# A change to a kernel

A Trainium2 kernel in raw Bass. Each change is traced through the code before it is run; then its result is given, and at the end why.

## The inputs

From the reference program:

~~~python
D_MODEL = 1024
BATCH = 1
SEQ = 2048
DEPTH = 1
DEC_BATCH = 8
DEC_SEQ = 1
PAST_LEN = 16384
PAGE_SIZE = 128
N_HEADS = 8
N_KV_HEADS = 2
HEAD_DIM = 64
Q_GROUP = N_HEADS // N_KV_HEADS
ATTN_DIM = N_HEADS * HEAD_DIM
KV_DIM = N_KV_HEADS * HEAD_DIM
WINDOW = 128
ATTN_BLOCK = WINDOW
ROPE_THETA = 10000.0
ATTN_SCALE = HEAD_DIM ** -0.5
CONV_CH = D_MODEL - ATTN_DIM
CONV_WIDTH = 31
MIX_DIM = ATTN_DIM + CONV_CH
IN_DIM = ATTN_DIM + 2 * KV_DIM + 2 * CONV_CH
N_GROUPS = 4
EXPERTS_PER_GROUP = 8
N_EXPERTS = N_GROUPS * EXPERTS_PER_GROUP
TOP_K_IN_GROUP = 2
D_FF_EXPERT = 256
DISPATCH_BLOCK = 128
LN_EPS = 1e-5
NEG_INF = -1e30
ALPHA = (2.0 * DEPTH) ** 0.25
BETA = (8.0 * DEPTH) ** -0.25
kernel_name = "hymba_swa_sink_conformer_hiermoe_step"
_drawn_inputs = setup_inputs
def setup_inputs(seed: int = 0) -> dict:
    key = jax.random.key(seed)
    ks = jax.random.split(key, 24)
    def nrm(k, shape, scale):
        return jax.random.normal(k, shape, jnp.float32) * scale
    col_scale = jnp.ones((IN_DIM,), jnp.float32).at[ATTN_DIM + KV_DIM:ATTN_DIM + 2 * KV_DIM].set(BETA)
    return {
        "x_prompt": nrm(ks[0], (BATCH, SEQ, D_MODEL), 1.0),
        "x_sample": nrm(ks[1], (DEC_BATCH, DEC_SEQ, D_MODEL), 1.0),
        "cache_k": nrm(ks[2], (DEPTH, DEC_BATCH, WINDOW, N_KV_HEADS, HEAD_DIM), 1.0),
        "cache_v": nrm(ks[3], (DEPTH, DEC_BATCH, WINDOW, N_KV_HEADS, HEAD_DIM), 0.5),
        "state_conv": nrm(ks[4], (DEPTH, DEC_BATCH, CONV_WIDTH - 1, CONV_CH), 0.5),
        "w_in": nrm(ks[5], (DEPTH, D_MODEL, IN_DIM), D_MODEL ** -0.5) * col_scale,
        "b_in": nrm(ks[6], (DEPTH, IN_DIM), 0.02),
        "sinks": nrm(ks[7], (DEPTH, N_HEADS), 1.0),
        "conv_w": nrm(ks[8], (DEPTH, CONV_WIDTH, CONV_CH), CONV_WIDTH ** -0.5),
        "conv_b": nrm(ks[9], (DEPTH, CONV_CH), 0.02),
        "ln_conv_g": 1.0 + nrm(ks[10], (DEPTH, CONV_CH), 0.05),
        "ln_conv_b": nrm(ks[11], (DEPTH, CONV_CH), 0.02),
        "w_out": nrm(ks[12], (DEPTH, MIX_DIM, D_MODEL), MIX_DIM ** -0.5) * BETA,
        "b_out": nrm(ks[13], (DEPTH, D_MODEL), 0.02),
        "ln1_g": 1.0 + nrm(ks[14], (DEPTH, D_MODEL), 0.05),
        "ln1_b": nrm(ks[15], (DEPTH, D_MODEL), 0.02),
        "w_router_group": nrm(ks[16], (DEPTH, D_MODEL, N_GROUPS), D_MODEL ** -0.5),
        "w_router_expert": nrm(ks[17], (DEPTH, D_MODEL, N_GROUPS, EXPERTS_PER_GROUP), D_MODEL ** -0.5),
        "w1": nrm(ks[18], (DEPTH, N_EXPERTS, D_MODEL, D_FF_EXPERT), D_MODEL ** -0.5),
        "w3": nrm(ks[19], (DEPTH, N_EXPERTS, D_MODEL, D_FF_EXPERT), D_MODEL ** -0.5),
        "w2": nrm(ks[20], (DEPTH, N_EXPERTS, D_FF_EXPERT, D_MODEL), D_FF_EXPERT ** -0.5) * BETA,
        "ln2_g": 1.0 + nrm(ks[21], (DEPTH, D_MODEL), 0.05),
        "ln2_b": nrm(ks[22], (DEPTH, D_MODEL), 0.02),
    }
def setup_inputs(seed=0):
    import zlib
    import numpy as np
    out = dict(_drawn_inputs(seed))
    spreads = {}
    factors = {'sinks': 59.807,
     'conv_b': 4.322,
     'ln_conv_g': 3.164,
     'ln_conv_b': 7.161,
     'ln2_b': 2.834,
     'b_out': 3.217}
    for name, (base, spread) in spreads.items():
        noise = np.random.default_rng([zlib.crc32(name.encode()), seed]).standard_normal(out[name].shape)
        drawn = base * np.exp(spread * noise) if base else spread * noise
        out[name] = __import__('jax').numpy.asarray(drawn.astype(out[name].dtype))
    for name, factor in factors.items():
        out[name] = (out[name] * factor).astype(out[name].dtype)
    return out
~~~

## The kernel

This version passes the check below. Parts that the changes do not touch are left out, as marked.

~~~python
from contextlib import ExitStack
import numpy as np
import concourse.bass as bass
from concourse import mybir
F32 = mybir.dt.float32
I32 = mybir.dt.int32
U32 = mybir.dt.uint32
ALU = mybir.AluOpType
ACT = mybir.ActivationFunctionType
AX = mybir.AxisListType.X
P = 128
D = 1024
SEQ = 2048
DEC = 8
HEADS, KVH, HD = 8, 2, 64
# ... lines 16 to 23 left out
NG, EPG = 4, 8
NE = NG * EPG
FF = 256
# ... lines 27 to 32 left out
KD = D // P
CC = CH // P
NT = SEQ // P
TOK = SEQ + DEC
PAIRS = 2 * TOK
U = P // 2
NU = (PAIRS + NE * U - 2) // U
NB = -(-NU // 2)
RING = 3
WR = 4
WCOLS = 2 * KD * FF + 2 * D
# ... lines 44 to 46 left out
MAXC = -(-TOK // P)
NBT = 2 * NB
assert NBT <= P
UN = 6
CAP = MAXC * P
# ... lines 52 to 123 left out
def after(eng, sem, tile, per=1):
    if isinstance(tile, int) and tile < 0:
        return
    eng.wait_ge(sem, (tile + 1) * per)
# ... lines 128 to 139 left out
def layer(nc, a, o, scratch):
    with ExitStack() as ctx:
        s = {n: ctx.enter_context(nc.semaphore(n)) for n in SEMS}
        def sb(name, cols, dt=F32, rows=P):
            return ctx.enter_context(nc.sbuf_tensor(name, [rows, cols], dt))
# ... lines 145 to 147 left out
        h_dram, acc_dram, slots_dram, u_dram, conv_dram, at_dram = scratch
# ... lines 149 to 155 left out
        wmem = big[:, 8192:32768]
        assert WR * WCOLS <= 32768 - 8192
        w_up = view(big[:, 0:2 * KD * FF], m=2, k=KD, f=FF).rearrange("p m k f -> p k m f")
# ... lines 159 to 164 left out
        ln_g, ln_b, bx = (lnx[:, D * i:D * (i + 1)] for i in range(3))
# ... lines 166 to 170 left out
        counts = sb("counts", NE)
        slot_v = [sb(f"slot_v{i}", 4) for i in range(2)]
        slot_i = [sb(f"slot_i{i}", 2, I32) for i in range(2)]
# ... lines 174 to 178 left out
        def take(cols):
            at = used[0]
# ... lines 181 to 223 left out
        NROW = DEC * (TAPS - 1) // 2
# ... lines 225 to 229 left out
        lst, lmv, lrs, lve = sm[:, 72:84], sm[:, 84:86], sm[:, 86:87], sm[:, 87:88]
# ... lines 231 to 233 left out
        e2s = [sm[:, 126:128], sm[:, 128:130]]
        g2s, r2s = sm[:, 130:132], sm[:, 132:134]
        route = sb("route", 5 * NE)
        le, ohs, rk, ttr_out = (route[:, NE * i:NE * (i + 1)] for i in range(4))
        oh1 = [sm[:, 134:134 + NE], sm[:, 166:166 + NE]]
        oh2 = [sm[:, 198:198 + NE], route[:, 4 * NE:5 * NE]]
# ... lines 240 to 243 left out
        M0 = ctx.enter_context(nc.psum_tensor("M0", [P, 512], F32))
# ... lines 245 to 257 left out
        tab = view(sb("tab", 2 * UN)[:, :], j=UN, w=2)
# ... lines 259 to 262 left out
        nblk_i = sb("nblk_i", 1, I32)
# ... lines 264 to 266 left out
        block_i = sb("block_i", 3 * NBT + 4 * UN, I32)
# ... lines 268 to 279 left out
        OUT_IN = [NT] + list(range(NT))
# ... lines 281 to 285 left out
        def rows_of(tile):
            return DEC if tile == NT else P
        def set_bank(half, i):
            at = (i % KVH) * 4 * P + (i // KVH) * 2 * P
            return (bank_S, bank_T)[half][:, at:at + 2 * P]
        def rows_at(tile, side):
            at = side * HD if tile == NT else 0
# ... lines 293 to 299 left out
        def _(sp):
# ... lines 301 to 307 left out
            def load_w_conv(piece, k0, k1):
                src = a["w_conv"].rearrange("p (k n) -> p k n", k=KD)[:, k0:k1, :]
                sp.dma_start(w_conv[:, k0:k1, :], src).then_inc(s[f"wc_in{piece}"], 16)
# ... lines 311 to 330 left out
            sp.dma_start(slots_dram, a["slots"]).then_inc(s["slots_in"], 16)
# ... lines 332 to 335 left out
            for src, dst in (("cache_k", "new_k_sample"), ("cache_v", "new_v_sample")):
                sp.dma_start(o[dst][:, 0:WIN - 1, :], a[src][:, 1:WIN, :]).then_inc(s["s_kc"], 16)
# ... lines 338 to 355 left out
            def load_matrix(i, q, m):
                e, at = i * WR + q, q * WCOLS + 2 * D * m
                k = 2 if m == 2 else KD
                if not isinstance(e, int):
                    sp.wait_ge(s["eids_ok"], 1)
                if not isinstance(e, int) or e:
                    sp.wait_ge(s[f"w{m}_ld"], e * 16)
                src = a[("w1", "w3", "w2")[m]][bass.ds(q * EPG + i, 1)].rearrange("e (p k) n -> (e p) (k n)", k=k)
                sp.dma_start(wmem[:, at:at + 2 * D], src).then_inc(s[f"w{m}_ld"], 16)
# ... lines 365 to 384 left out
            def load_x(c):
                tile = OUT_IN[c]
                after(sp, s["o1_ev"], c - 2)
                if tile == NT:
                    for half in range(2):
                        cols = slice(512 * half, 512 * (half + 1))
# ... lines 391 to 393 left out
            def store_h(c):
                tile = OUT_IN[c]
                n = rows_of(tile)
                after(sp, s["h_ok"], c)
                sp.dma_start(h_dram[P * tile:P * tile + n, :], r[c % 2][0:n, :]).then_inc(s[f"h_out{c % 2}"], 16)
                sp.dma_start(acc_dram[P * tile:P * tile + n, :], r[c % 2][0:n, :]).then_inc(s[f"h_out{c % 2}"], 16)
            for step in range(STEPS):
# ... lines 401 to 424 left out
                if step == 3:
                    sp.dma_start(ln_g, a["ln1_g"].partition_broadcast(P)).then_inc(s["ln1_in"], 16)
                    sp.wait_ge(s["pe_sB"], 1)
                    sp.dma_start(ln_b, a["ln1_b"].partition_broadcast(P)).then_inc(s["ln1_in"], 16)
                if CHUNKS - 1 in CHUNK_OF[step]:
                    sp.wait_ge(s["cv_ev"], CHUNKS)
                    dst = conv_dram.rearrange("(w i) (c h p) -> c h i w p", i=32, c=2, h=2)
                    for part, (lo, hi) in enumerate(((0, 16), (16, WINS))):
                        for h in range(2):
                            for c in range(2):
                                at = h * 64 + c * 32
                                sp.dma_start(dst[c, h][:, lo:hi, :], conv_sb[at:at + 32, lo:hi, :]).then_inc(s[f"cvd_st{part}"], 16)
                        if part == 0:
# ... lines 438 to 459 left out
                if c + 2 <= NT:
                    if c >= 1:
                        load_attn(c + 2)
                    load_x(c + 2)
                if 1 <= c <= 3 * (WR - 1):
                    if c == 4:
                        sp.wait_ge(s["cvd_st1"], 64)
                    load_matrix(0, 1 + (c - 1) // 3, (c - 1) % 3)
# ... lines 468 to 474 stand in the diff
                sp.wait_ge(s["eids_ok"], 1)
                sp.wait_ge(s["pe_dn"], done)
                load(i, q)
            with sp.Fori(1, NE // WR) as i:
                for q in range(WR):
                    replace(i, q)
            sp.wait_ge(s["y_out"], 16 * n_blocks)
            for t in range(NT + 1):
                n = rows_of(t)
                sp.dma_start(out_t[0:n, t], acc_dram[t * P:t * P + n, :]).then_inc(s[f"c_in{group_of(t)}"], 16)
            for t in range(NT + 1):
                n = rows_of(t)
# ... lines 487 to 493 left out
        def _(pe):
            mm, tr = nc.tensor.matmul, nc.tensor.transpose
            def conv_in(i):
                lhs, n = xT_of(i), rows_of(CONV_IN[i])
# ... lines 498 to 507 left out
            def project_in(dst, load, c0, c1, sem):
                lhs, n = xT_of(load), rows_of(LOADS[load])
# ... lines 510 to 532 left out
            def flip(bank, sm_h, sem):
                for i in range(4):
                    for w in range(2):
                        at = (2 * i + w) * P
                        last = tr(bank[:, at:at + P], sm_h[:, i, w * P:(w + 1) * P], ident)
                last.then_inc(sem, 1)
            def values(t, half, pt):
                pt4 = pt.rearrange("p (g kv) w t -> p g kv w t", kv=KVH)
                for w in range(2):
                    key_tile = t if w == t % 2 else t - 1
                    for kv in range(KVH):
                        last = mm(M0[kv * HD:(kv + 1) * HD, half * 2 * P:(half + 1) * 2 * P],
# ... lines 545 to 547 left out
            def conv_part(chunk, part):
                if part == 0:
# ... lines 550 to 554 left out
                for slot in range(4 * part, 4 * part + 4):
# ... lines 556 to 560 left out
                if part == 1:
                    last.then_inc(s["pe_cv"], 1)
            def sample_piece(step):
                if step == 1:
# ... lines 565 to 575 left out
                    for c in range(CC):
                        for i in range(2):
                            at = (c // 2) * 512 + (c % 2) * 2 * NROW + i * NROW
# ... lines 579 to 590 left out
                elif step == 3:
                    pe.wait_ge(s["sA_ev"], 2)
                    tr(M0[0:64, 128:256], sT, ident).then_inc(s["pe_sC"], 1)
                elif step == 4:
                    pe.wait_ge(s["s_p"], 1)
                    tr(M0[:, 128:192], Ps, ident[0:64, 0:64]).then_inc(s["pe_sD"], 1)
# ... lines 597 to 652 left out
            def rank(c):
                n = rows_of(OUT_IN[c])
                after(pe, s["oh_ok"], c)
                after(pe, s["rk_ev"], c - 1)
                mm(M0[0:n, 64:64 + NE], C["before"][0:n, 0:n], ohs[0:n, :], start=True, stop=True)
                mm(M0[:, 64 + NE:64 + 2 * NE], C["ones"][0:n, :], ohs[0:n, :], start=True, stop=True).then_inc(s["pe_rk"], 1)
# ... lines 659 to 730 left out
            for c in range(1, NT + 3):
                if 2 <= c <= NT:
                    project_out(c, 0, "pe_o0")
                if c + 1 <= NT:
                    turn_z(c + 1)
                if 0 <= c - 2:
                    if c == 2:
                        after(pe, s["at_ev"], NT - 1)
# ... lines 739 to 748 stand in the diff
                          start=True, stop=True)
                if q == 0:
                    last.then_inc(s["pe_dn"], 1)
            last.then_inc(s["pe_tab"], 1)
            pe.wait_ge(s["eids_ok"], 1)
            n_blocks = pe.value_load(nblk_i[0:1, :], min_val=PAIRS // P + 1, max_val=NB)
            def turn(b, j, i):
                pe.wait_ge(s[f"xg_in{j}"], 16 * (i + 1))
# ... lines 757 to 760 left out
            def weights_at(b):
                return pe.value_load(block_i[0:1, bass.ds(2 * b + NBT, 1)], min_val=0, max_val=(WR - 1) * WCOLS)
            def up(b, j, i):
                loaded = pe.value_load(block_i[0:1, bass.ds(2 * b, 1)], min_val=16, max_val=16 * NE)
                off = weights_at(b)
# ... lines 766 to 768 left out
                after(pe, s["g_ok"], b - RING)
                both = wmem[:, bass.ds(off, 2 * KD * FF)].rearrange("p (m k f) -> p k m f", m=2, k=KD)
                lower, upper = (UP[j][h * U:(h + 1) * U, :].rearrange("p (m f) -> p m f", m=2) for h in range(2))
                for k in range(KD):
                    if k % (KD // 2) == 0:
                        after(pe, s[f"wu{k // (KD // 2)}_ok"], b)
                    mm(lower, xgT[:, k, 0:U], both[:, k], start=(k == 0), stop=(k == KD - 1))
                    last = mm(upper, xgT[:, k, U:P], w_up[:, k], start=(k == 0), stop=(k == KD - 1))
                    if k == KD // 2 - 1:
                        last.then_inc(s["pe_mid"], 1)
                last.then_inc(s["pe_up"], 1)
            def turn_g(b):
                after(pe, s["g_ok"], b)
                after(pe, s["gT_ev"], b - 1)
                for k in range(2):
                    last = tr(M0[:, k * P:(k + 1) * P], gu[:, k::2], ident)
                last.then_inc(s["pe_gT"], 1)
            def down(b):
                loaded = pe.value_load(block_i[0:1, bass.ds(2 * b, 1)], min_val=16, max_val=16 * NE)
                off = weights_at(b)
# ... lines 789 to 793 left out
                for half in range(2):
                    cols = slice(half * 512, (half + 1) * 512)
                    for k in range(2):
                        mm(bank_S[0:U, cols], gT[:, k, 0:U], wmem[:, bass.ds(off + 2 * KD * FF + k * D + half * 512, 512)],
                           start=(k == 0), stop=(k == 1))
                        last = mm(bank_S[U:P, cols], gT[:, k, U:P], w_dn[:, k, cols], start=(k == 0), stop=(k == 1))
                last.then_inc(s["pe_dn"], 1)
            turn(0, 0, 0)
            for b in range(RING):
# ... lines 803 to 805 left out
                turn(b + 1, (b + 1) % RING, (b + 1) // RING)
                if b:
                    down(b - 1)
            with pe.Fori(1, NB // RING) as i:
                for j in range(RING):
                    b = i * RING + j
                    with pe.If(b < n_blocks):
                        up(b, j, i)
                    with pe.If(b - 1 < n_blocks):
                        turn_g(b - 1)
                    with pe.If(b + 1 < n_blocks):
                        turn(b + 1, (j + 1) % RING, i + (j + 1) // RING)
                    with pe.If(b - 1 < n_blocks):
                        down(b - 1)
            with pe.If(NB - 1 < n_blocks):
                turn_g(NB - 1)
                down(NB - 1)
        @block.scalar
        def _(act):
            fn = nc.scalar.activation
            for dst, src in ((b_conv, a["b_in"][:, QKV:].partition_broadcast(P)),
                             (b_qkv, a["b_in"][:, 0:QKV].partition_broadcast(P)), (cw.rearrange("p c j -> p (c j)"), a["cw"]),
                             (nsink[:, :], a["sinks_set"].partition_broadcast(P)), (wr[:, :], a["wr"])):
                act.dma_start(dst, src).then_inc(s["params_in"], 16)
# ... lines 830 to 832 left out
            for i, tile in enumerate(CONV_IN):
                n = rows_of(tile)
                after(act, s["c_ev"], i)
                fn(cgb[i % 2][0:n, :], cgb[i % 2][0:n, :], ACT.Sigmoid).then_inc(s["sig_ok"], 1)
            def exps(smx, c0, sem_in, sem_out, t):
# ... lines 838 to 841 left out
                fn(es[:, c0:c0 + G], dd[:, c0:c0 + G], ACT.Exp).then_inc(sem_out, 1)
            def sample_piece(step):
                if step == 1:
                    act.wait_ge(s["pe_sA"], 1)
                    for c in range(CC):
                        at = (c // 2) * 512 + (c % 2) * 2 * NROW
                        fn(ext[:, c, :, 0:TAPS - 1], bank_S[:, at:at + 2 * NROW].rearrange("p (b j) -> p b j", b=DEC), ACT.Copy)
                    fn(ext[:, :, :, TAPS - 1], view(M0[:, 64:96], c=CC, b=DEC), ACT.Copy)
                    fn(KsT[:, :, 0:WIN - 1], T8[:, :, 0:WIN - 1], ACT.Copy)
                    fn(KsT[:, :, WIN - 1], M0[:, 96:96 + DEC], ACT.Copy)
                    fn(qTs.rearrange("p g b -> p (g b)"), M0[:, 0:32], ACT.Copy).then_inc(s["sA_ev"], 1)
                elif step == 2:
                    act.wait_ge(s["pe_sB"], 1)
                    sT4 = view(sT, b=DEC, kv=KVH, g=G)
                    for kv, bank in enumerate((M0[:, 0:DEC * G], bank_T[:, 0:DEC * G])):
                        last = fn(sT4[:, :, kv, :], view(bank, b=DEC, g=G), ACT.Copy)
                    last.then_inc(s["sA_ev"], 1)
                elif step == 3:
                    act.wait_ge(s["sm_ok"], 1)
                    fn(Ps, M0[0:64, 128:256], ACT.Exp, bias=s_nm, scale=SCALE, accum_out=s_rs)
                    fn(s_es, s_dd, ACT.Exp).then_inc(s["s_exp"], 1)
                elif step == 4:
                    act.wait_ge(s["pe_sD"], 1)
                    fn(PTs, M0[:, 128:192], ACT.Copy).then_inc(s["sD_ev"], 1)
                elif step == 5:
                    act.wait_ge(s["pe_sF"], 1)
                    o_v = M0[:, 256:256 + 64].rearrange("p (b kv g) -> p kv g b", b=DEC, kv=KVH)
                    fn(mix_sT[0:HD, 0:G], o_v[0:HD, 0], ACT.Copy)
                    fn(mix_sT[HD:P, 0:G], o_v[HD:P, 1], ACT.Copy).then_inc(s["s_fin"], 1)
                elif step == 6:
                    act.wait_ge(s["pe_sN"], 1)
                    fn(cn[0][0:DEC, :], M0[0:DEC, :], ACT.Copy).then_inc(s["sN_ev"], 1)
            def normal_conv(c):
                n = rows_of(OUT_IN[c])
                after(act, s["cnm_ok"], c)
                after(act, s["pe_z"], c - 2)
                fn(z[c % 2][0:n, :], cn[c % 2][0:n, :], ACT.Identity, bias=cnm[c % 2][0:n, :],
                   scale=crs[c % 2][0:n, :]).then_inc(s["z_ev"], 1)
            def swish_conv(c):
                n = rows_of(OUT_IN[c])
                after(act, s["zl_ok"], c)
                fn(zsig[:, :, 0:n], zlin[:, :, 0:n], ACT.Sigmoid).then_inc(s["zs_ok"], 1)
            def scale_h(c):
                n = rows_of(OUT_IN[c])
                after(act, s["dg_ok"], c)
                after(act, s["lrs_ok"], c)
                fn(r[c % 2][0:n, :], r[c % 2][0:n, :], ACT.Copy, scale=lrs[0:n, :]).then_inc(s["lz_ok"], 1)
            def gate_exps(c):
                n = rows_of(OUT_IN[c])
                after(act, s["ro_nm"], c)
                fn(eg4[0:n, :], lg8[0:n, 0:NG], ACT.Exp, bias=ngm[0:n, :], scale=1.0, accum_out=gsum[0:n, :]).then_inc(s["ro_e1"], 1)
                after(act, s["ro_d"], c)
                fn(re2[0:n, :], rd[0:n, :], ACT.Exp).then_inc(s["ro_e2"], 1)
            def turned_h(c):
                n = rows_of(OUT_IN[c])
                after(act, s["pe_hT"], c)
                after(act, s["pe_ro"], c - 1)
                fn(hT[:, :, 0:n], T8[:, :, 0:n], ACT.Copy).then_inc(s["hT_ev"], 1)
            for step in range(STEPS):
                t = step - 2
                S, VB = 0 <= t < NT, 0 <= t - 1 < NT
                if S:
# ... lines 904 to 906 left out
                    fn(qT.rearrange("p g t -> p (g t)"), bank_S[:, 0:AD], ACT.Copy)
                    fn(kT2[:, (t % 2) * P:(t % 2 + 1) * P], bank_S[:, AD:AD + P], ACT.Copy).then_inc(s["T_ev"], 1)
                if VB:
                    after(act, s["pe_vB"], t - 1)
                    after(act, s["at_st"], t - 2, per=16)
                    fn(at_sb, M0[:, :], ACT.Copy).then_inc(s["at_ev"], 1)
# ... lines 913 to 921 left out
                if S:
                    after(act, s["pe_fA"], t)
                    fn(ptA.rearrange("p i w t -> p (i w t)"), bank_T[:, :], ACT.Copy).then_inc(s["ptA_ev"], 1)
                if step == NT + 1:
                    swish_conv(1)
                for chunk in CHUNK_OF[step]:
                    after(act, s["pe_cv"], chunk)
                    fn(conv_sb[:, :, chunk * 8:chunk * 8 + 8], M1[:, :].rearrange("p (j w) -> p w j", j=8),
                       ACT.Copy).then_inc(s["cv_ev"], 1)
                if S:
                    after(act, s["pe_fB"], t)
                    fn(ptB.rearrange("p i w t -> p (i w t)"), bank_S[:, :], ACT.Copy).then_inc(s["ptB_ev"], 1)
# ... lines 934 to 955 stand in the diff
                after(act, s["pe_xg"], b)
                after(act, s["pe_up"], b - 1)
                fn(xgT.rearrange("p k t -> p (k t)"), bank_T[:, :], ACT.Copy).then_inc(s["xgT_ev"], 1)
            def gated(b, j):
                after(act, s["pe_up"], b)
                after(act, s["g_ok"], b - 1)
                fn(sg, UP[j][:, 0:FF], ACT.Sigmoid).then_inc(s["a_sig"], 1)
            def result(b, j, j6):
                after(act, s["pe_dn"], b + 1)
                after(act, s["y_out"], b - RING, per=16)
                fn(ye[:, j * D:j * D + 512], bank_S[:, 0:512], ACT.Copy, scale=tab[:, j6, 1:2]).then_inc(s["y_ev0"], 1)
            def second_unit(b):
# ... lines 968 to 999 stand in the diff
                slots(b + RING + 1, (b + RING + 1) % UN)
            with act.Fori(1, (NB + UN) // UN) as i:
                for j in range(UN):
                    b = i * UN + j
                    with act.If(b < n_blocks):
# ... lines 1005 to 1012 stand in the diff
                        copy_down(b)
                    with act.If(b + RING + 1 < n_blocks):
                        slots(b + RING + 1, (j + RING + 1) % UN)
            for t in range(NT + 1):
                n = rows_of(t)
                act.wait_ge(s["c_dg"], t + 1)
                act.wait_ge(s["c_rs"], 1 + group_of(t))
                zz = out_t[0:n, t]
                fn(zz, zz, ACT.Copy, scale=c_rs[0:n, t:t + 1]).then_inc(s["c_z"], 1)
        @block.vector
        def _(v):
            tt, ts, stt = nc.vector.tensor_tensor, nc.vector.tensor_scalar, nc.vector.scalar_tensor_tensor
            cp, ttr = nc.vector.tensor_copy, nc.vector.tensor_tensor_reduce
            v.memset(lg8, NEG)
            v.memset(counts[:, :], 0.0)
            v.wait_ge(s["params_in"], 16 * (5 + DEC))
            v.wait_ge(s["const_in"], 16)
            ts(nsink[:, :], nsink[:, :], -1.0, None, ALU.mult)
            ts(s_ns, s_ns, -1.0, None, ALU.mult)
            for i, tile in enumerate(CONV_IN):
                n, b = rows_of(tile), i % 2
                after(v, s["pe_x"], i)
                side = rows_at(tile, 1)
                tt(cgb[b][0:n, :], CG[b][side, :], b_conv[side, CH:], ALU.add)
                after(v, s["u_st"], i - 2, per=16)
                tt(u[b][0:n, :], CA[b][0:n, :], b_conv[0:n, 0:CH], ALU.add).then_inc(s["c_ev"], 1)
                after(v, s["sig_ok"], i)
                v.drain()
                tt(u[b][0:n, :], u[b][0:n, :], cgb[b][0:n, :], ALU.mult).then_inc(s["u_ok"], 1)
            def softmax_max(half, smx, sem_pe, sem_ev, sem_nm, sem_flip, t):
# ... lines 1043 to 1048 left out
                for i in range(G):
                    last = ttr(smx[:, i, :], set_bank(half, i), mask, 1.0, 3 * NEG, ALU.add, ALU.max, mx[:, c0 + i:c0 + i + 1])
                last.then_inc(sem_ev, 1)
                v.drain()
                stt(nm[:, c0:c0 + G], mx[:, c0:c0 + G], -SCALE, nsink[:, c0:c0 + G], ALU.mult, ALU.min)
                v.drain()
                tt(dd[:, c0:c0 + G], nm[:, c0:c0 + G], nsink[:, c0:c0 + G], ALU.subtract).then_inc(sem_nm, 1)
            def softmax_norm(half, smx, sem_exp, sem_ok, t):
                after(v, sem_exp, t)
                c0 = half * G
                tt(li[:, c0:c0 + G], rs[:, c0:c0 + G], es[:, c0:c0 + G], ALU.add)
# ... lines 1060 to 1062 left out
                for i in range(G):
                    last = ts(smx[:, i, :], smx[:, i, :], li[:, c0 + i:c0 + i + 1], None, ALU.mult)
                last.then_inc(sem_ok, 1)
            def rotate(dst, c0, heads, tile):
                n = rows_of(tile)
                cs = C["rope"][0:n, tile * 2 * HALF:(tile + 1) * 2 * HALF].rearrange("p (w i) -> p w i", w=2)
                cols = slice(c0, c0 + heads * HD)
                qv, rc = (b[0:n, cols].rearrange("p (h i) -> p h i", i=HALF) for b in (qk, rot_c))
                tt(rc, qv, cs[:, 0:1, :].broadcast_to([n, 2 * heads, HALF]), ALU.mult)
                tt(qv, qv, cs[:, 1:2, :].broadcast_to([n, 2 * heads, HALF]), ALU.mult)
# ... lines 1073 to 1075 left out
                tt(d4[:, :, 0, :], c4[:, :, 0, :], s4[:, :, 1, :], ALU.subtract)
                return tt(d4[:, :, 1, :], c4[:, :, 1, :], s4[:, :, 0, :], ALU.add)
            def sample_conv():
                v.wait_ge(s["sA_ev"], 1)
                for c in range(CC):
                    tt(prod[:, c], ext[:, c], cw[:, c:c + 1, 0:TAPS].broadcast_to([P, DEC, TAPS]), ALU.mult)
# ... lines 1082 to 1088 left out
            def sample_max():
                v.wait_ge(s["pe_sC"], 1)
                nc.vector.tensor_reduce(s_mx, M0[0:64, 128:256], AX, ALU.max)
                v.drain()
                stt(s_nm, s_mx, -SCALE, s_ns, ALU.mult, ALU.min)
                v.drain()
                tt(s_dd, s_nm, s_ns, ALU.subtract).then_inc(s["sm_ok"], 1)
            def sample_norm():
                v.wait_ge(s["s_exp"], 1)
                tt(s_li, s_rs, s_es, ALU.add)
# ... lines 1099 to 1101 left out
                ts(Ps, Ps, s_li, None, ALU.mult).then_inc(s["s_p"], 1)
            def conv_stats(c):
                n, b = rows_of(OUT_IN[c]), c % 2
                if OUT_IN[c] == NT:
# ... lines 1106 to 1112 left out
            def gain_conv(c, bank=M1):
                n = rows_of(OUT_IN[c])
                after(v, s["pe_z"], c)
                for q in range(CC):
                    last = ts(zlin[:, q, 0:n], bank[:, q * P:q * P + n], cw[:, q, TAPS + 1:TAPS + 2],
                              cw[:, q, TAPS + 2:TAPS + 3], ALU.mult, ALU.add)
                last.then_inc(s["zl_ok"], 1)
            def mix_conv(c):
                n = rows_of(OUT_IN[c])
                after(v, s["zs_ok"], c)
                after(v, s["pe_o1"], c - 2)
                tt(mix_of(c)[:, G:KD, 0:n], zlin[:, :, 0:n], zsig[:, :, 0:n], ALU.mult).then_inc(s["mix_ok"], 1)
            def add_half(c, half):
                n, b = rows_of(OUT_IN[c]), c % 2
                cols = slice(512 * half, 512 * (half + 1))
# ... lines 1128 to 1138 left out
                rows = rows_at(OUT_IN[c], half)
                stt(r[b][0:n, cols], xb[b][rows, cols], ALPHA, OUT[c][half][rows, :], ALU.mult, ALU.add
                    ).then_inc(s[f"o{half}_ev"], 1)
            def norm_h(c):
                n, b = rows_of(OUT_IN[c]), c % 2
                v.drain()
                for i in range(2):
                    nc.vector.bn_stats(lst[0:n, 6 * i:6 * i + 6], r[b][0:n, 512 * i:512 * (i + 1)])
                v.drain()
                after(v, s["lrs_ok"], c - 1)
# ... lines 1149 to 1154 stand in the diff
                after(v, s["ro_e1"], c - 1)
                cp(lg8[0:n, 0:NG], M0[0:n, 0:NG])
                cp(le[0:n, :], M0[0:n, NG:NG + NE]).then_inc(s["ro_ev"], 1)
                v.drain()
                nc.vector.max(g8[0:n, :], lg8[0:n, :])
                v.drain()
                nc.vector.max_index(gi_u[0:n, :], g8[0:n, :], lg8[0:n, :])
                ts(ngm[0:n, :], g8[0:n, 0:1], -1.0, None, ALU.mult).then_inc(s["ro_nm"], 1)
                v.drain()
                cp(gidx[0:n, :], gi_u[0:n, 0:1])
                v.drain()
                ts(pen[0:n, :], C["iota"][0:n, 0:NG], gidx[0:n, :], NEG, ALU.not_equal, ALU.mult)
                v.drain()
                le3 = le[0:n, :].rearrange("p (e g) -> p e g", g=NG)
                tt(le3, le3, pen[0:n, :].unsqueeze(1).broadcast_to([n, EPG, NG]), ALU.add)
# ... lines 1170 to 1174 left out
                tt(rd[0:n, :], v8[0:n, 1:2], v8[0:n, 0:1], ALU.subtract).then_inc(s["ro_d"], 1)
                v.drain()
                cp(e2s[c % 2][0:n, :], ei_u[0:n, 0:2])
                v.drain()
                after(v, s["pe_rk"], c - 1)
                ts(oh1[c % 2][0:n, :], C["iota"][0:n, 0:NE], e2s[c % 2][0:n, 0:1], None, ALU.is_equal)
                ts(oh2[c % 2][0:n, :], C["iota"][0:n, 0:NE], e2s[c % 2][0:n, 1:2], None, ALU.is_equal)
                v.drain()
                tt(ohs[0:n, :], oh1[c % 2][0:n, :], oh2[c % 2][0:n, :], ALU.add).then_inc(s["oh_ok"], 1)
            def route_gate(c):
                n, b = rows_of(OUT_IN[c]), c % 2
                after(v, s["ro_e1"], c)
                after(v, s["ro_e2"], c)
                stt(rr[0:n, :], re2[0:n, :], 1.0, gsum[0:n, :], ALU.add, ALU.mult)
                v.drain()
                nc.vector.reciprocal(g2s[0:n, 0:1], rr[0:n, :])
                v.drain()
                tt(g2s[0:n, 1:2], g2s[0:n, 0:1], re2[0:n, :], ALU.mult)
                v.drain()
                after(v, s[f"sc_out{b}"], c // 2 - 1, per=32)
                ts(slot_v[b][0:n, 1::2], g2s[0:n, :], 1.0 / ALPHA, None, ALU.mult)
                tile = OUT_IN[c]
                cp(slot_v[b][0:n, 0::2], C["tok"][0:n, tile:tile + 1].broadcast_to([n, 2]))
            def route_rank(c):
                n, b = rows_of(OUT_IN[c]), c % 2
                after(v, s["pe_rk"], c)
                tt(rk[0:n, :], M0[0:n, 64:64 + NE], counts[0:n, :], ALU.add)
                v.drain()
                tt(counts[:, :], counts[:, :], M0[:, 64 + NE:64 + 2 * NE], ALU.add).then_inc(s["rk_ev"], 1)
                ttr(ttr_out[0:n, :], oh1[b][0:n, :], rk[0:n, :], 1.0, 0.0, ALU.mult, ALU.add, r2s[0:n, 0:1])
                v.drain()
                ttr(ttr_out[0:n, :], oh2[b][0:n, :], rk[0:n, :], 1.0, 0.0, ALU.mult, ALU.add, r2s[0:n, 1:2])
                v.drain()
                stt(slot_i[b][0:n, :], e2s[b][0:n, :], float(CAP), r2s[0:n, :], ALU.mult, ALU.add).then_inc(s["slot_ok"], 1)
            for step in range(STEPS):
                t = step - 2
                I, S = step <= NT, 0 <= t < NT
                tile = QKV_IN[step] if I else None
                n = rows_of(tile)
                if S:
                    softmax_max(0, smA, s["pe_scA"], s["scA_ev"], s["nmA_ok"], s["pe_fA"], t)
                    softmax_max(1, smB, s["pe_scB"], s["scB_ev"], s["nmB_ok"], s["pe_fB"], t)
                    softmax_norm(0, smA, s["expA_ok"], s["pA_ok"], t)
                if I:
                    if tile == NT:
                        after(v, s["pe_x"], NT + 1)
                        half, side = QKV // 2, rows_at(NT, 1)
                        tt(qk[0:n, 0:half], P0[0:n, 0:half], b_qkv[0:n, 0:half], ALU.add)
                        tt(qk[0:n, half:], P1[side, 0:AD + KVD - half], b_qkv[side, half:AD + KVD], ALU.add).then_inc(s["q_ev"], 1)
                    else:
                        after(v, s["pe_q"], step - 1)
                        tt(qk[0:n, 0:AD], P0[0:n, :], b_qkv[0:n, 0:AD], ALU.add).then_inc(s["q_ev"], 1)
# ... lines 1227 to 1238 left out
                if step == 9:
                    gain_conv(0, M0)
# ... lines 1241 to 1246 left out
                if I:
                    after(v, s["pe_x"], NT + 1 + step)
                    if tile == NT:
                        tt(v_s[0:n, :], P1[side, 2 * KVD:QKV // 2], b_qkv[side, AD + KVD:], ALU.add).then_inc(s["kv_ev"], 1)
                    else:
                        tt(qk[0:n, AD:], P1[0:n, 0:KVD], b_qkv[0:n, AD:AD + KVD], ALU.add)
                        tt(V[tile % 3][0:n, :], P1[0:n, KVD:2 * KVD], b_qkv[0:n, AD + KVD:], ALU.add).then_inc(s["kv_ev"], 1)
                    v.drain()
                    if step == 1:
                        v.wait_ge(s["s_row"], 48)
                    rotate(k_r, AD, KVH, tile).then_inc(s["rope_k"], 1)
                if step == 1:
                    sample_conv()
            gain_conv(1)
# ... lines 1261 to 1268 stand in the diff
                    gain_conv(c + 1)
                if c <= NT:
                    add_half(c, 0)
                if 0 <= c - 2 <= NT:
# ... lines 1273 to 1286 stand in the diff
            v.drain()
            nc.vector.tensor_tensor_scan(cum, C["ones"][:, 0:NE], nblk, 0.0, ALU.mult, ALU.add)
            v.drain()
            ts(le_b[0:NBT, :], cum[0:NBT, :], C["tok"][0:NBT, 0:1], None, ALU.is_le)
            ts(ceil_i[0:1, :], cum[0:1, :], 1.0, None, ALU.add)
            v.drain()
            E = NE - 1
            ttr(junk0[0:NBT, 0:E], le_b[0:NBT, 0:E], C["ones"][0:NBT, 0:E], 1.0, 0.0, ALU.mult, ALU.add, bex[0:NBT, :])
            ttr(junk1[0:NBT, 0:E], le_b[0:NBT, 0:E], nblk[0:NBT, 0:E], 1.0, 0.0, ALU.mult, ALU.add, base[0:NBT, :])
            ttr(junk2[0:NBT, 0:E], le_b[0:NBT, 0:E], C["slot_step"][0:NBT, 0:E], 1.0, 0.0, ALU.mult, ALU.add, woff[0:NBT, :])
            ts(whole_i[0:1, :], ceil_i[0:1, :], 1, None, ALU.arith_shift_right)
            v.drain()
            ts(block_q[0:NBT, 0:1], bex[0:NBT, :], 16.0, 16.0, ALU.mult, ALU.add)
            tt(at_b[0:NBT, :], C["tok"][0:NBT, 0:1], base[0:NBT, :], ALU.subtract)
            cp(block_q[0:NBT, 1:2], woff[0:NBT, :])
            v.drain()
            stt(at_e[0:NBT, :], bex[0:NBT, :], 2.0 * MAXC, at_b[0:NBT, :], ALU.mult, ALU.add)
            v.drain()
            ts(block_q[0:NBT, 2:3], at_e[0:NBT, :], float(U), None, ALU.mult).then_inc(s["tab_build"], 1)
            cp(nblk_i[0:1, :], whole_i[0:1, NE - 1:NE])
# ... lines 1307 to 1310 left out
            cp(block_i[0:1, 0:3 * NBT], M0[0:1, 0:3 * NBT]).then_inc(s["eids_ok"], 1)
            v.drain()
            n_blocks = v.value_load(nblk_i[0:1, :], min_val=PAIRS // P + 1, max_val=NB)
            def swiglu(b, j):
                after(v, s["a_sig"], b)
                tt(gs, UP[j][:, 0:FF], sg, ALU.mult)
                v.drain()
                after(v, s["pe_gT"], b - 1)
                tt(gu, UP[j][:, FF:2 * FF], gs, ALU.mult).then_inc(s["g_ok"], 1)
            def turned(b):
                after(v, s["pe_gT"], b)
                after(v, s["pe_dn"], b)
                cp(gT.rearrange("p k t -> p (k t)"), M0[:, 0:FF]).then_inc(s["gT_ev"], 1)
            def result(b, j, j6):
                after(v, s["pe_dn"], b + 1)
                after(v, s["y_out"], b - RING, per=16)
                ts(ye[:, j * D + 512:(j + 1) * D], bank_S[:, 512:], tab[:, j6, 1:2], None, ALU.mult).then_inc(s["y_ev1"], 1)
            for b in range(UN):
                if b:
                    turned(b - 1)
                swiglu(b, b % RING)
                if b:
                    result(b - 1, (b - 1) % RING, b - 1)
            with v.Fori(1, (NB + UN) // UN) as i:
                for j in range(UN):
                    b = i * UN + j
                    with v.If(b - 1 < n_blocks):
                        turned(b - 1)
                    with v.If(b < n_blocks):
                        swiglu(b, j % RING)
                    with v.If(b - 1 < n_blocks):
                        result(b - 1, (j - 1) % RING, (j - 1) % UN)
            v.memset(c_ve, 1.0)
            v.wait_ge(s["ln2_in"], 32)
            for t in range(NT + 1):
                n = rows_of(t)
# ... lines 1347 to 1357 left out
                stt(zz, zz, c_mv[0:n, t, 0:1], ln_g[0:n, :], ALU.subtract, ALU.mult).then_inc(s["c_dg"], 1)
        @block.gpsimd
        def _(g):
# ... lines 1361 to 1368 left out
            for i in range(2):
                src = a["state_conv"].rearrange("(i b) j n -> i (b j) n", i=2)[i]
                g.dma_start(state_n[0:NROW, i], src).then_inc(s["s_state"], 16)
# ... lines 1372 to 1382 left out
            def rstd_conv(c):
                n, b = rows_of(OUT_IN[c]), c % 2
# ... lines 1385 to 1390 left out
                gtt(cve[b][0:n, :], cmv[b][0:n, 0:1], crs[b][0:n, :], ALU.mult)
                g.drain()
                gts(cnm[b][0:n, :], cve[b][0:n, :], -1.0, None, ALU.mult).then_inc(s["cnm_ok"], 1)
            def rstd_h(c):
                n = rows_of(OUT_IN[c])
# ... lines 1396 to 1398 left out
                gtt(lrs[0:n, :], lve[0:n, :], C["mhalf"][0:n, :], ALU.pow).then_inc(s["lrs_ok"], 1)
# ... lines 1400 to 1403 left out
            def scatter(c):
                n, b = rows_of(OUT_IN[c]), c % 2
                if c == 0:
                    g.wait_ge(s["slots_in"], 16)
                after(g, s["slot_ok"], c)
                for k in range(2):
                    g.indirect_dma_start(slots_dram, bass.IndirectOffsetOnAxis(ap=slot_i[b][0:n, k:k + 1], axis=0),
                                         slot_v[b][0:n, 2 * k:2 * k + 2], None).then_inc(s[f"sc_out{b}"], 16)
            def bias_h(c):
                n = rows_of(OUT_IN[c])
                after(g, s["lz_ok"], c)
                gtt(r[c % 2][0:n, :], r[c % 2][0:n, :], ln_b[0:n, :], ALU.add).then_inc(s["h_ok"], 1)
# ... lines 1416 to 1418 left out
            gts(bx, bx, 1.0 / ALPHA, None, ALU.mult)
            g.drain()
            bias_x(0)
            for c in range(NT + 4):
                if c + 2 <= NT:
                    rstd_conv(c + 2)
                if c + 1 <= NT:
                    bias_x(c + 1)
                if 0 <= c - 3:
# ... lines 1428 to 1433 stand in the diff
            hold_ge(s["h_out1"], 16 * NT)
            hold_ge(s["dummy_out"], 80)
            n_blocks = g.value_load(nblk_i[0:1, :], min_val=PAIRS // P + 1, max_val=NB)
            def gather(b, j, j6, n):
                hold_ge(s[f"tab_in{j6}"], 32 * (n + 1))
                hold(s["pe_xg"], b - RING)
                gcp(idx[:, j6:j6 + 1], tab[:, j6, 0:1]).then_inc(s["idx_ok"], 1)
                hold_ge(s["idx_ok"], b + 1)
                g.indirect_dma_start(xg[j], None, h_dram,
                                     bass.IndirectOffsetOnAxis(ap=idx[:, j6:j6 + 1], axis=0)).then_inc(s[f"xg_in{j}"], 16)
            def add_rows(b, j, j6):
# ... lines 1445 to 1448 left out
                g.indirect_dma_start(acc_dram, bass.IndirectOffsetOnAxis(ap=idx[:, j6:j6 + 1], axis=0),
                                     ye[:, j * D:(j + 1) * D], None, compute_op=ALU.add).then_inc(s["y_out"], 16)
            for b in range(RING):
                gather(b, b, b, 0)
            for b in range(UN):
                gather(b + RING, b % RING, (b + RING) % UN, (b + RING) // UN)
                if b:
                    add_rows(b - 1, (b - 1) % RING, b - 1)
            with g.Fori(1, (NB + UN) // UN) as i:
                for j in range(UN):
                    b = i * UN + j
                    with g.If(b + RING < n_blocks):
                        gather(b + RING, j % RING, (j + RING) % UN, i + (j + RING) // UN)
                    with g.If(b - 1 < n_blocks):
                        add_rows(b - 1, (j - 1) % RING, (j - 1) % UN)
            for m in range(3):
                g.wait_ge(s[f"w{m}_ld"], 16 * NE)
            for t in range(NT + 1):
                for q, (lo, hi) in enumerate(RSTD):
                    if t == max(0, lo - 1):
                        n = rows_of(lo) if hi - lo == 1 else P
                        g.wait_ge(s["c_ve"], q + 1)
                        gtt(c_rs[:, lo:hi], c_ve[:, lo:hi], C["mhalf"].broadcast_to([P, hi - lo]), ALU.pow).then_inc(s["c_rs"], 1)
                n = rows_of(t)
                g.wait_ge(s["c_z"], t + 1)
                gtt(out_t[0:n, t], out_t[0:n, t], ln_b[0:n, :], ALU.add).then_inc(s["c_y"], 1)
INS = {
# ... lines 1476 to 1479 left out
    "w1": (NE, D, FF), "w3": (NE, D, FF), "w2": (NE, FF, D), "ln2_g": (1, D), "ln2_b": (1, D),
# ... lines 1481 to 1489 left out
def kernel(**inputs):
# ... lines 1491 to 1498 left out
    h_dram = nc.dram_tensor("h_rows", (TOK + 2 * P, D), F32, kind="Internal").ap()
    acc_dram = nc.dram_tensor("sum_rows", (TOK + 2 * P, D), F32, kind="Internal").ap()
    slots_dram = nc.dram_tensor("slot_rows", (NE * CAP, 2), F32, kind="Internal").ap()
    u_dram = nc.dram_tensor("u_rows", (SEQ + 32, CH), F32, kind="Internal").ap()
    conv_dram = nc.dram_tensor("conv_rows", (SEQ, CH), F32, kind="Internal").ap()
    at_dram = nc.dram_tensor("attn_cols", (NT, P, AD), F32, kind="Internal").ap()
    layer(nc, a, o, (h_dram, acc_dram, slots_dram, u_dram, conv_dram, at_dram))
    got = run_bass_kernel_spmd(nc, [arrays], core_ids=[0]).results[0]
    return tuple(got[f"out_{name}"].reshape(shape) for name, (_, shape) in OUTS.items())
~~~

## The check

Each version is built for the chip and then run in the instruction-level simulator with its race detector on. The run must end, and the outputs must be finite and agree with the reference within bounds. A version can fail by a data race, a semaphore race, a deadlock, NaN or inf, wrong values, a read of memory that it has not written, or a refusal by the build. The simulator fills memory that was never written with NaN and refuses most reads of bytes that still belong to an earlier tile. The race detector takes semaphore waits and drains, with what follows from them, as order. Queue order serves between TensorE's matmuls and transposes, except in the row-tile case below; on another engine it does not order a compute instruction's write after an earlier compute instruction's read, whatever the distance. It also counts as data races, when nothing orders them, two engines on one PSUM bank and 32-partition quadrant, reads included; two matmuls from different row tiles of one tiling mode into one bank and quadrant; and two Pool instructions in which different Q7 cores both read or both write the same 16 partitions, the cores being counted from each operand's start partition. A wait on an engine's compute instruction covers its earlier compute instructions. Most reads of SBUF or PSUM bytes last written under another tensor's name are refused, padding included.

## Change 1, to the kernel above

~~~diff
--- before.py
+++ after.py
@@ -468,7 +468,16 @@
             store_h(NT)
             sp.dma_start(ln_g, a["ln2_g"].partition_broadcast(P)).then_inc(s["ln2_in"], 16)
             sp.dma_start(ln_b, a["ln2_b"].partition_broadcast(P)).then_inc(s["ln2_in"], 16)
+            def list_half(b, h):
+                at = sp.value_load(block_i[0:1, bass.ds(2 * b + h + 2 * NBT, 1)], min_val=0, max_val=NE * CAP - U)
+                sp.dma_start(tab[h * U:(h + 1) * U, b], slots_dram[bass.ds(at, U), :]).then_inc(s[f"tab_in{b}"], 16)
+            sp.wait_ge(s["sc_out0"], 32 * (NT // 2 + 1))
+            sp.wait_ge(s["sc_out1"], 32 * (NT // 2))
             sp.wait_ge(s["eids_ok"], 1)
+            list_half(0, 0)
+            for b in range(1, RING + 1):
+                list_half(b, 0)
+                list_half(b, 1)
             n_blocks = sp.value_load(nblk_i[0:1, :], min_val=PAIRS // P + 1, max_val=NB)
             def replace(i, q):
                 done = sp.value_load(cum_i[0:1, bass.ds((i - 1) * WR + q, 1)], min_val=1, max_val=NB + 1)
@@ -739,10 +748,12 @@
                     router(c - 2)
                 if c <= NT:
                     project_out(c, 1, "pe_o1")
-                if 0 <= c - 2:
+                if 0 <= c - 2 and c - 1 != NT:
                     rank(c - 2)
                 if 0 <= c - 1 <= NT:
                     turn_h(c - 1)
+                if c - 1 == NT:
+                    rank(c - 2)
             pe.wait_ge(s["tab_build"], 1)
             for q in range(3):
                 last = mm(M0[0:1, q * NBT:(q + 1) * NBT], block_q[0:NBT, q:q + 1], ident[0:NBT, 0:NBT],
@@ -934,22 +945,23 @@
                 if step == NT:
                     normal_conv(1)
             for c in range(NT + 3):
-                if 0 <= c - 1 <= NT:
+                if 0 <= c - 1 < NT:
                     scale_h(c - 1)
                 if c + 2 <= NT:
                     normal_conv(c + 2)
                 if 2 <= c + 1 <= NT:
                     swish_conv(c + 1)
-                if 0 <= c - 2:
+                if 0 <= c - 2 and c - 1 != NT:
                     gate_exps(c - 2)
                 if 0 <= c - 1 <= NT:
                     turned_h(c - 1)
-            act.wait_ge(s["eids_ok"], 1)
+                if c - 1 == NT:
+                    gate_exps(c - 2)
             act.wait_ge(s["sc_out0"], 32 * (NT // 2 + 1))
             act.wait_ge(s["sc_out1"], 32 * (NT // 2))
-            n_blocks = act.value_load(nblk_i[0:1, :], min_val=PAIRS // P + 1, max_val=NB)
-            def slots(b, j6):
-                for h in range(2):
+            act.wait_ge(s["eids_ok"], 1)
+            def slots(b, j6, halves=(0, 1)):
+                for h in halves:
                     at = act.value_load(block_i[0:1, bass.ds(2 * b + h + 2 * NBT, 1)], min_val=0, max_val=NE * CAP - U)
                     act.dma_start(tab[h * U:(h + 1) * U, j6], slots_dram[bass.ds(at, U), :]).then_inc(s[f"tab_in{j6}"], 16)
             def turned(b):
@@ -968,32 +980,31 @@
                 loaded = act.value_load(block_i[0:1, bass.ds(2 * b + 1, 1)], min_val=16, max_val=16 * NE)
                 off = act.value_load(block_i[0:1, bass.ds(2 * b + 1 + NBT, 1)], min_val=0, max_val=(WR - 1) * WCOLS)
                 return loaded, off
-            def copy_up(b, part):
+            def copy_up(b):
                 loaded, off = second_unit(b)
                 for m in range(2):
                     act.wait_ge(s[f"w{m}_ld"], loaded)
-                if part == 0:
-                    after(act, s["pe_mid"], b - 1)
-                else:
-                    after(act, s["pe_up"], b - 1)
-                ks = slice(part * KD // 2, (part + 1) * KD // 2)
-                src = wmem[:, bass.ds(off, 2 * KD * FF)].rearrange("p (m k f) -> p m k f", m=2, k=KD)[:, :, ks, :]
-                fn(w_up.rearrange("p k m f -> p m k f")[:, :, ks, :], src, ACT.Copy).then_inc(s[f"wu{part}_ok"], 1)
+                for part in range(2):
+                    if part == 0:
+                        after(act, s["pe_mid"], b - 1)
+                    else:
+                        after(act, s["pe_up"], b - 1)
+                    ks = slice(part * KD // 2, (part + 1) * KD // 2)
+                    src = wmem[:, bass.ds(off, 2 * KD * FF)].rearrange("p (m k f) -> p m k f", m=2, k=KD)[:, :, ks, :]
+                    fn(w_up.rearrange("p k m f -> p m k f")[:, :, ks, :], src, ACT.Copy).then_inc(s[f"wu{part}_ok"], 1)
             def copy_down(b):
                 loaded, off = second_unit(b)
                 act.wait_ge(s["w2_ld"], loaded)
                 after(act, s["pe_dn"], b)
                 fn(big[:, 2 * KD * FF:WCOLS], wmem[:, bass.ds(off + 2 * KD * FF, 2 * D)], ACT.Copy).then_inc(s["wd_ok"], 1)
-            for b in range(RING + 1):
-                slots(b, b)
-            copy_up(0, 0)
-            copy_up(0, 1)
+            slots(0, 0, (1,))
+            copy_up(0)
             turned(0)
+            n_blocks = act.value_load(nblk_i[0:1, :], min_val=PAIRS // P + 1, max_val=NB)
             for b in range(UN):
                 gated(b, b % RING)
                 turned(b + 1)
-                copy_up(b + 1, 0)
-                copy_up(b + 1, 1)
+                copy_up(b + 1)
                 if b:
                     result(b - 1, (b - 1) % RING, b - 1)
                 copy_down(b)
@@ -1005,8 +1016,7 @@
                         gated(b, j % RING)
                     with act.If(b + 1 < n_blocks):
                         turned(b + 1)
-                        copy_up(b + 1, 0)
-                        copy_up(b + 1, 1)
+                        copy_up(b + 1)
                     with act.If(b - 1 < n_blocks):
                         result(b - 1, (j - 1) % RING, (j - 1) % UN)
                     with act.If(b < n_blocks):
@@ -1149,6 +1159,11 @@
                 nc.vector.bn_aggr(lmv[0:n, :], lst[0:n, :]).then_inc(s["lstat_ok"], 1)
                 v.drain()
                 stt(r[b][0:n, :], r[b][0:n, :], lmv[0:n, 0:1], ln_g[0:n, :], ALU.subtract, ALU.mult).then_inc(s["dg_ok"], 1)
+            def finish_h(c):
+                n, b = rows_of(OUT_IN[c]), c % 2
+                v.drain()
+                after(v, s["lrs_ok"], c)
+                stt(r[b][0:n, :], r[b][0:n, :], lrs[0:n, :], ln_b[0:n, :], ALU.mult, ALU.add).then_inc(s["h_ok"], 1)
             def route_top(c):
                 n = rows_of(OUT_IN[c])
                 after(v, s["pe_ro"], c)
@@ -1261,8 +1276,10 @@
             mix_conv(1)
             v.wait_ge(s["ln1_in"], 48)
             for c in range(NT + 4):
-                if 0 <= c - 3:
+                if 0 <= c - 3 < NT - 1:
                     route_rank(c - 3)
+                if c == NT + 1:
+                    finish_h(NT)
                 if c + 2 <= NT:
                     conv_stats(c + 2)
                 if 2 <= c + 1 <= NT:
@@ -1273,14 +1290,24 @@
                     route_top(c - 2)
                 if 2 <= c + 1 <= NT:
                     mix_conv(c + 1)
+                if c == NT + 1:
+                    route_rank(NT - 1)
                 if 0 <= c - 2 <= NT:
                     route_gate(c - 2)
                 if c <= NT:
                     add_half(c, 1)
                     norm_h(c)
+            n = rows_of(OUT_IN[NT])
+            after(v, s["pe_rk"], NT)
+            tt(rk[0:n, :], M0[0:n, 64:64 + NE], counts[0:n, :], ALU.add)
             v.drain()
+            tt(counts[:, :], counts[:, :], M0[:, 64 + NE:64 + 2 * NE], ALU.add).then_inc(s["rk_ev"], 1)
+            ttr(ttr_out[0:n, :], oh1[NT % 2][0:n, :], rk[0:n, :], 1.0, 0.0, ALU.mult, ALU.add, r2s[0:n, 0:1])
+            v.drain()
+            ttr(ttr_out[0:n, :], oh2[NT % 2][0:n, :], rk[0:n, :], 1.0, 0.0, ALU.mult, ALU.add, r2s[0:n, 1:2])
             ts(ceil_i[:, :], counts[:, :], 1.0, U - 1.0, ALU.max, ALU.add)
             v.drain()
+            stt(slot_i[NT % 2][0:n, :], e2s[NT % 2][0:n, :], float(CAP), r2s[0:n, :], ALU.mult, ALU.add).then_inc(s["slot_ok"], 1)
             ts(whole_i[:, :], ceil_i[:, :], 6, None, ALU.arith_shift_right)
             v.drain()
             cp(nblk, whole_i[:, :])
@@ -1428,6 +1455,7 @@
                     scatter(c - 3)
                 if c <= NT:
                     rstd_h(c)
+                if c < NT:
                     bias_h(c)
             hold_ge(s["eids_ok"], 1)
             hold_ge(s["h_out0"], 16 * (NT + 2))
~~~

### Trace

1. The diff, in order:
- SP: adds `list_half`, which fills `tab` slots 0 to 3 from `slots_dram` on `tab_in0..3`, after waits on `sc_out0`, `sc_out1`, `eids_ok`.
- PE: for c = 17 (c - 1 = NT = 16), `rank(15)` moves behind `turn_h(16)`; M0 and `pe_rk`.
- ACT loop: `scale_h(16)` dropped; `gate_exps(15)` moves behind `turned_h(16)`.
- ACT head: `eids_ok` wait moved, `slots` takes `halves`, `copy_up` loops over both parts, `slots(0, 0, (1,))` replaces four full calls, and the `n_blocks` load moves later.
- Vector: new `finish_h(16)`, writing `r[0]`, reading `lrs` and `ln_b`, incrementing `h_ok`.
- Vector loop: `route_rank` runs in place for positions 0 to 14, `route_rank(15)` moves to c = 17 ahead of `route_gate(15)`, and rank 16 is inlined after the loop.
- Pool: `bias_h(16)` dropped.

2. SP lists. Slots 1, 2 and 3 get two halves from SP, 32 each. Slot 0 gets 16 from SP (half 0) and 16 from ACT (half 1). `gather` waits `tab_in{j6}` >= 32 * (n + 1), so 32 for slot 0 needs both full DMAs. Could a later increment fill that count? The next writer of slot 0 is `slots(6, 0)` at ACT b = 2, after `result(1)`, which waits `pe_dn` for work that follows gather 0 through `xg_in0`. The count closes. The `slots_dram` reads wait 32 * 9 = 288 on `sc_out0` and 32 * 8 = 256 on `sc_out1`, all 17 scatters, so the list data is complete on both queues. `block_i` is covered by `eids_ok` on each queue.

3. The norm of `OUT_IN[16]`. `finish_h(16)` runs at c = 17: `v.drain()` orders the `stt` that wrote `r[0]` in `norm_h(16)`, and `after(v, s["lrs_ok"], c)` waits 17 for `lrs`. `(r * lrs) + ln_b` is the old scale followed by the old bias. `ln_b` is in SBUF, loaded under `ln1_in`, and the vector engine waits 48 on it before the loop. SP overwrites `ln_b` only after `store_h(NT)`, which waits `h_ok` >= 17.

4. Two engines now increment `h_ok`: Pool 16 times, vector once. Can the vector increment stand in for a Pool one? `lrs_ok` = 17 is posted by `rstd_h(16)`, which follows `bias_h(15)` on Pool, and a wait on an engine's compute instruction covers its earlier compute instructions. So the vector increment is always the 17th. `lz_ok` now ends at 16, and Pool's last printed wait on it, in `bias_h(15)`, asks for 16. Closed.

5. Is there a cycle at c = 17? Vector: `route_rank(14)` needs `pe_rk` 15, issued by PE at c = 16. `finish_h(16)` needs `lrs_ok` 17. Pool reaches `rstd_h(16)` after `scatter(13)` (`slot_ok` 14, vector c = 16) and `bias_h(15)` (`lz_ok` 16, ACT c = 16). `route_top(15)` needs `pe_ro` 16 and `ro_e1` 15. `route_rank(15)` needs `pe_rk` 16: PE does `router(15)`, `turn_h(16)` (needs `h_ok` 17, already given), then `rank(15)` (needs `oh_ok` 16 and `rk_ev` 15, both given). ACT does `turned_h(16)`, then `gate_exps(15)`, and `route_gate(15)` follows. No cycle in the printed lines.

6. M0 at the move. `rank(15)` writes M0 after `oh_ok` 16, past the vector reads in `route_top(15)`. Vector reads columns 64 to 127 after `pe_rk` 16. `router(16)` writes M0 at PE c = 18; its waits are in left-out lines. `rk_ev` 16 now comes earlier than before, so a wait on it would be met no later. Nothing new is shown wrong here.

7. What does `scatter(15)` read, and does `slot_ok` still cover it? It reads `slot_i[1]` and `slot_v[1]`, with one wait: `after(g, s["slot_ok"], c)`, i.e. `slot_ok` >= 16.
- Middle trip, c = 10: `route_rank(7)` runs at the top and posts `slot_ok` 8. `route_gate(7)` wrote `slot_v[1]` at c = 9. Posting covers both buffers.
- Last trips, old: `route_gate(15)` at c = 17, `route_rank(15)` at c = 18. Covered.
- New, c = 17: `route_rank(NT - 1)` posts `slot_ok` 16 with its final `stt`, and only then comes `route_gate(15)`, whose `ts(slot_v[b][0:n, 1::2], ...)` and `cp(slot_v[b][0:n, 0::2], ...)` write `slot_v[1]`.
Pool at c = 18 has only `scatter(15)` to do. After `slot_ok` 16 it may issue both indirect DMAs while `route_gate(15)` still waits for `ro_e1` 16. No wait in `scatter` names anything that follows the gate's writes. The `slot_v[1]` read and the two vector writes are unordered, and the DMA may carry tile 13's tokens and gates.

8. The same move has a second side. `route_gate(15)` holds `after(v, s[f"sc_out{b}"], c // 2 - 1, per=32)`: 15 // 2 - 1 = 6, so `sc_out1` >= 224, meaning scatters 1, 3, ..., 13 have landed. That wait used to stand before the `slot_i[1]` write of `route_rank(15)`. Now the `stt(slot_i[b]...)` comes first. The last `sc_out1` wait before it is the one in `route_gate(13)` (5, so 192), covering scatter 11. Does `lrs_ok` 17 help, since Pool issued `scatter(13)` before `rstd_h(16)`? By the printed lines it shows issue only; the Trainium skill's page on DMA bandwidth and descriptors makes the full completion semaphore the evidence that a DMA has finished. So, by those lines, the overwrite of `slot_i[1]` is unordered against the index reads of `scatter(13)`.

9. Rank 16 in the tail. `route_gate(16)` ran at c = 18 with `sc_out0` >= 32 * 8 = 256, covering scatter 14. `slot_i[0]` and `slot_v[0]` are therefore safe, and `slot_ok` 17 follows both. `counts` is updated, then a drain stands before `ceil_i` reads it; `r2s` has its drain before the `stt`. This part closes.

10. ACT `copy_up`. The order of waits and copies per part is the same as two calls, with the second register load gone. `copy_up(0)` needs no `n_blocks`, and the value is loaded before the `Fori`. Closed.

11. Weighing. The SP lists, the shared `h_ok` and the tail hold. Moving `route_rank(15)` ahead of `route_gate(15)` leaves the `slot_v[1]` writes against `scatter(15)` unordered on every schedule, and likely the `slot_i[1]` overwrite against `scatter(13)`, met first. Wrong tokens or gates could follow, but the race detector should report first. The forecast is a data race in SBUF.

Verdict before the run: it fails with a data race (chance of passing: 4 in 100).

### Result

The version failed with a data race.

~~~text
RaceCondition: Single-core race (core 0)
WRITE(slot_v1) without proper synchronization with prior op READ(slot_v1) that updates sc_out1 to 240, but this WRITE only waited on sc_out1 >= 224. The prior op is SDMA packets on SWDGE queue 0 (qPoolDynamic) engines 0,1,2,3,4,5,6,7,8,9,10,11,12,13,14,15 (#33 on engine 0).
Prior Instruction I-10358 :  PL DMACopy out=[dt.float32@slot_rows_set:[[2, 69632], [1, 2]]] in=[dt.float32@slot_v1_set:[[4, 128], [1, 2]], dt.int32@slot_i1_set:[[2, 128], [1, 1]], R[Pool_last_index_10356]] queue=qPoolDynamic mode=Copy oob_is_err=True cce_op=AluOpType.bypass single_packet=False ant_dge_precooked=False  update:S[sc_out1]+=16
Current Instruction I-9458 : DVE TensorScalarPtr wait:S[sc_out1]>=224 out=[dt.float32@slot_v1_set+1:[[4, 128], [2, 2]]] in=[dt.float32@work_set+12034:[[12144, 128], [1, 2]], 0.8408964152537146] op0=AluOpType.mult reverse0=False op1=AluOpType.bypass reverse1=False apply_transpose=False is_tensor_scalar_addr=False is_scalar_tensor_tensor=False is_tensor_tensor_scan=False negate_second_output=False 
~~~

## Trying a fix

Step 7 found it: sc_out1 240 is 224 plus the first scatter(15) DMA, which reads slot_v1 unordered against the ts in route_gate(15), whose wait was 224. Calling route_rank(NT - 1) after that gate also cures step 8's slot_i1 pair and keeps rank 15 within c = 17.

~~~diff
--- before.py
+++ after.py
@@ -1291,8 +1291,8 @@
                 if 2 <= c + 1 <= NT:
                     mix_conv(c + 1)
+                if 0 <= c - 2 <= NT:
+                    route_gate(c - 2)
                 if c == NT + 1:
                     route_rank(NT - 1)
-                if 0 <= c - 2 <= NT:
-                    route_gate(c - 2)
                 if c <= NT:
                     add_half(c, 1)
~~~

The slot_ok 16 increment now follows both slot_v1 writes, and the sc_out1 wait for 224 precedes the slot_i1 write. The new order makes rank 15 wait for ro_e1 and ro_e2 at 16, but gate_exps(15) needs only turned_h(16) and earlier vector work, so no cycle appears. Left-out waits in router(16) on M0, and faults elsewhere in this wide change that the first race hid, are the remaining risk; neither looks likely. Chance of passing: 88 in 100.

The patched version passed the check.

The pass confirms the order gate 15, then rank 15; the patched version was not run on a chip. It cures the `slot_v[1]` fault. The try's "also cures step 8's slot_i1 pair" is not shown: no run reported that pair, though the write now follows the wait for 224. Given up: the read of M0 and `rk_ev` 16 now wait for `ro_e1` and `ro_e2` at 16. The forecast on `router(16)` rested on left-out lines.

## Why change 1 failed

By the code, `slot_ok` is the only wait in `scatter(15)`, so its post has to follow the last writes of both `slot_i` and `slot_v`. Before the change, rank 15 ran at c = 18, after gate 15 at c = 17.

A chip could be harmed too: nothing holds the scatter back, so the tokens and gates of c = 13 could go into the slots of c = 15.

The trace in hindsight. The forecast was right, and step 7 decided it.

Step 11 is false where it ranks "the `slot_i[1]` overwrite against `scatter(13)`, met first": the reported pair is `slot_v1` against `scatter(15)`, although the `slot_i[1]` overwrite comes earlier on the vector queue.

Step 8's counts recount correctly (192 before, 224 in gate 15), but the run does not confirm its unordered pair. Likely `finish_h(16)`'s wait for `lrs_ok` 17 orders it, since `scatter(13)` precedes `rstd_h(16)` on Pool, where a left-out `g.drain()` stands before the post of `lrs_ok`. The patched version lacks the doubt, since its rank 15 follows gate 15's wait for 224.

Step 7 says "tile 13's tokens and gates", but `OUT_IN[13]` is tile 12: the stale data are those of c = 13.

Step 6 left M0 partly to left-out waits; the patched version, which reads M0 for rank 15 after gate 15 but still at c = 17, passed.

To carry over. When a block that posts a semaphore is moved ahead of its neighbour, list every buffer that is read behind a wait on that semaphore, and check that each one's last write still precedes the post, or is covered by another wait before the read.
